# A change to a kernel

A Trainium2 kernel in Tile for eight cores. Each change is traced through the code before it is run; then its result is given, and at the end why.

## The inputs

From the reference program:

~~~python
D_MODEL = 1024
BATCH = 1
SEQ = 256
DEPTH = 1
SSM_WIDTH = D_MODEL // 2
SSM_GROUP = 16
SSM_GROUPS = SSM_WIDTH // SSM_GROUP
SSM_STATE = 64
DT_MIN = 1e-3
DT_MAX = 1e-1
ATTN_HEADS = 8
HEAD_DIM = 64
ATTN_WIDTH = ATTN_HEADS * HEAD_DIM
MOBA_BLOCK = 256
MOBA_TOPK = 3
Q_CHUNK = 16
D_FF = 4 * D_MODEL
RMS_EPS = 1e-6
NEG_INF = -1e30
IN_COLS = SSM_WIDTH + 3 * ATTN_WIDTH + 2 * D_MODEL
kernel_name = "hybrid_s5_moba_gated_block"
_drawn_inputs = setup_float32
def setup_float32(seed: int = 0) -> dict:
    key = jax.random.key(0)
    ks = jax.random.split(key, 24)
    f32 = jnp.float32
    def nrm(k, shape, scale):
        return jax.random.normal(k, shape, f32) * scale
    def gain(k):
        return 1.0 + 0.01 * jax.random.normal(k, (DEPTH, D_MODEL), f32)
    x = jax.random.normal(ks[0], (BATCH, SEQ, D_MODEL), f32)
    lam_re = -0.5 + 0.01 * jax.random.normal(ks[1], (DEPTH, SSM_GROUPS, SSM_STATE), f32)
    lam_im = (math.pi * jnp.arange(SSM_STATE, dtype=f32))[None, None, :] \
        + 0.01 * jax.random.normal(ks[2], (DEPTH, SSM_GROUPS, SSM_STATE), f32)
    log_dt = jax.random.uniform(ks[3], (DEPTH, SSM_GROUPS), f32,
                                minval=math.log(DT_MIN), maxval=math.log(DT_MAX))
    return {
        "x": x,
        "g_pre_mix": gain(ks[4]),
        "w_in": nrm(ks[5], (DEPTH, D_MODEL, IN_COLS), D_MODEL ** -0.5),
        "lam_re": lam_re,
        "lam_im": lam_im,
        "log_dt": log_dt,
        "b_re": nrm(ks[6], (DEPTH, SSM_GROUPS, SSM_STATE, SSM_GROUP), (2 * SSM_GROUP) ** -0.5),
        "b_im": nrm(ks[7], (DEPTH, SSM_GROUPS, SSM_STATE, SSM_GROUP), (2 * SSM_GROUP) ** -0.5),
        "c_re": nrm(ks[8], (DEPTH, SSM_GROUPS, SSM_GROUP, SSM_STATE), (2 * SSM_STATE) ** -0.5),
        "c_im": nrm(ks[9], (DEPTH, SSM_GROUPS, SSM_GROUP, SSM_STATE), (2 * SSM_STATE) ** -0.5),
        "d_skip": nrm(ks[10], (DEPTH, SSM_WIDTH), 1.0),
        "w_glu": nrm(ks[11], (DEPTH, SSM_WIDTH, SSM_WIDTH), SSM_WIDTH ** -0.5),
        "b_glu": nrm(ks[12], (DEPTH, SSM_WIDTH), 0.01),
        "w_branch_a": nrm(ks[13], (DEPTH, SSM_WIDTH, D_MODEL), SSM_WIDTH ** -0.5),
        "w_branch_b": nrm(ks[14], (DEPTH, ATTN_WIDTH, D_MODEL), ATTN_WIDTH ** -0.5),
        "w_out": nrm(ks[15], (DEPTH, D_MODEL, D_MODEL), D_MODEL ** -0.5),
        "g_post_mix": gain(ks[16]),
        "g_pre_ffn": gain(ks[17]),
        "w_ff1": nrm(ks[18], (DEPTH, D_MODEL, D_FF), D_MODEL ** -0.5),
        "w_ff2": nrm(ks[19], (DEPTH, D_FF, D_MODEL), D_FF ** -0.5),
        "g_post_ffn": gain(ks[20]),
    }
def setup_float32(seed=0):
    import zlib
    import numpy as np
    out = dict(_drawn_inputs(seed))
    spreads = {}
    factors = {'g_pre_mix': 5.971,
     'lam_re': 200.0,
     'b_glu': 62.422,
     'g_post_mix': 200.0,
     'g_pre_ffn': 200.0,
     'g_post_ffn': 200.0,
     'lam_im': 35.56,
     'log_dt': 40.056,
     'b_re': 50.28,
     'b_im': 50.416,
     'c_re': 50.008,
     'c_im': 49.168}
    for name, (base, spread) in spreads.items():
        noise = np.random.default_rng([zlib.crc32(name.encode()), seed]).standard_normal(out[name].shape)
        drawn = base * np.exp(spread * noise) if base else spread * noise
        out[name] = __import__('jax').numpy.asarray(drawn.astype(out[name].dtype))
    for name, factor in factors.items():
        out[name] = (out[name] * factor).astype(out[name].dtype)
    return out
def setup_inputs():
    return {k: jnp.asarray(v).astype(jnp.bfloat16) for k, v in setup_float32(0).items()}
~~~

## The kernel

This version passes the check below.

~~~python
import math
import concourse.bass as bass
from concourse import mybir
ALL = ("core_a", "core_b", "hbm")
BF = mybir.dt.bfloat16
F32 = mybir.dt.float32
F32R = mybir.dt.float32r
F16 = mybir.dt.float16
I32 = mybir.dt.int32
OP = mybir.AluOpType
ACTF = mybir.ActivationFunctionType
GROUP = [list(range(8))]
NEG = -1e30
EPS = 1e-6
MAGIC = 12582912.0
TWO_PI = 6.2831849
def input_shard_spec():
    cols = (None, None, ALL)
    return {
        "lam_re": (None, ALL, None),
        "lam_im": (None, ALL, None),
        "log_dt": (None, ALL),
        "b_re": (None, ALL, None, None),
        "b_im": (None, ALL, None, None),
        "c_re": (None, ALL, None, None),
        "c_im": (None, ALL, None, None),
        "d_skip": (None, ALL),
        "w_branch_a": cols,
        "w_branch_b": cols,
        "w_out": (None, ALL, None),
        "g_post_mix": (None, None),
        "w_ff1": cols,
        "w_ff2": (None, ALL, None),
    }
def kernel(tc, ins, outs):
    nc = tc.nc
    V, A, G, T, SP = nc.vector, nc.scalar, nc.gpsimd, nc.tensor, nc.sync
    out = outs[0][0]
    with (
        tc.sbuf_pool(name="sb", bufs=1) as sb,
        tc.psum_pool(name="ps", bufs=7) as psp,
        tc.psum_pool(name="pw", bufs=1) as pwp,
        tc.manual_schedule(),
    ):
        def bank(shape, dtype=F32, name="bank"):
            return psp.tile(shape, dtype, name=name, tag="bank")
        def t(shape, dtype=F32, name="t"):
            return sb.tile(shape, dtype, name=name, tag=name)
        def bc(ap, axis, shape):
            return ap.unsqueeze(axis).to_broadcast(shape)
        xn = t([128, 2, 1024], BF, "xn")
        xs = ins["x"][0].rearrange("(j t) d -> t j d", t=4)
        lr = t([128, 2], BF, "lr")
        li = t([128, 2], BF, "li")
        gpre_b = t([128, 8], BF, "gpre_b")
        ldt4 = t([128, 4], BF, "ldt4")
        bre = t([128, 2, 16], BF, "bre")
        bim = t([128, 2, 16], BF, "bim")
        A.preload_act_table(ACTF.Sin)
        cnat = t([64, 2, 64], BF, "cnat")
        SP.dma_start(out=xn[:, 0, :], in_=xs[0:2])
        SP.dma_start(out=xn[:, 1, :], in_=xs[2:4])
        A.dma_start(out=li[:], in_=ins["lam_im"][0].rearrange("(i g) p -> (g p) i", g=2))
        A.dma_start(out=lr[:], in_=ins["lam_re"][0].rearrange("(i g) p -> (g p) i", g=2))
        A.dma_start(out=bre[:], in_=ins["b_re"][0].rearrange("(i g) p h -> (g p) i h", g=2))
        A.dma_start(out=bim[:], in_=ins["b_im"][0].rearrange("(i g) p h -> (g p) i h", g=2))
        G.dma_start(out=ldt4[:], in_=ins["log_dt"][0:1].to_broadcast([128, 4]))
        G.dma_start(out=gpre_b[:], in_=ins["g_pre_mix"][0].rearrange("(p f) -> p f", f=8))
        pid = SP.partition_id()
        win = ins["w_in"][0].rearrange("(p f) (c n) -> p f c n", f=8, n=512)
        wqk = t([128, 8, 2, 64], BF, "wqk")
        wsv = t([128, 8, 2, 64], BF, "wsv")
        SP.dma_start(out=wsv[:], in_=win[:, :, 0:4:3, bass.ds(pid * 64, 64)])
        SP.dma_start(out=cnat[:, 0, :], in_=ins["c_re"][0].rearrange("g h p -> (g h) p"))
        SP.dma_start(out=cnat[:, 1, :], in_=ins["c_im"][0].rearrange("g h p -> (g h) p"))
        dsk_b = t([64, 1], BF, "dsk_b")
        SP.dma_start(out=dsk_b[:], in_=ins["d_skip"].rearrange("o c -> c o"))
        SP.dma_start(out=wqk[:], in_=win[:, :, 1:3, bass.ds(pid * 64, 64)])
        wing = ins["w_in"][0].rearrange("(p f) (c n) -> p f c n", f=8, n=1024)
        wg = t([128, 8, 2, 128], BF, "wg")
        SP.dma_start(out=wg[:], in_=wing[:, :, 2:4, bass.ds(pid * 128, 128)])
        wglu = t([128, 4, 512], BF, "wglu")
        SP.dma_start(out=wglu[:], in_=ins["w_glu"][0].rearrange("(p f) n -> p f n", f=4))
        bglu = t([128, 512], BF, "bglu")
        SP.dma_start(out=bglu[:], in_=ins["b_glu"][0:1].to_broadcast([128, 512]))
        wbb = t([128, 4, 128], BF, "wbb")
        SP.dma_start(out=wbb[:], in_=ins["w_branch_b"][0].rearrange("(p f) n -> p f n", f=4))
        wba = t([128, 4, 128], BF, "wba")
        SP.dma_start(out=wba[:], in_=ins["w_branch_a"][0].rearrange("(p f) n -> p f n", f=4))
        wo = t([128, 1024], BF, "wo")
        SP.dma_start(out=wo[:], in_=ins["w_out"][0])
        xo = t([128, 256], BF, "xo")
        gmo = t([128, 256], BF, "gmo")
        gfo = t([128, 256], BF, "gfo")
        gms = ins["g_post_mix"][0].rearrange("(c f) -> c f", c=4).unsqueeze(0).to_broadcast([32, 4, 256])
        gfs = ins["g_post_ffn"][0].rearrange("(c f) -> c f", c=4).unsqueeze(0).to_broadcast([32, 4, 256])
        SP.dma_start(
            out=xo[:],
            in_=ins["x"][0].rearrange("(a r t) (c f) -> r a t c f", a=2, r=8, c=4)[bass.ds(pid, 1)],
        )
        SP.dma_start(out=gmo[:], in_=gms)
        SP.dma_start(out=gfo[:], in_=gfs)
        gpo = t([128, 256], BF, "gpo")
        gps = ins["g_pre_ffn"][0].rearrange("(c f) -> c f", c=4).unsqueeze(0).to_broadcast([32, 4, 256])
        SP.dma_start(out=gpo[:], in_=gps)
        w1 = t([128, 4, 2, 512], BF, "w1")
        w1s = ins["w_ff1"][0].rearrange("(c b p) n -> b p c n", b=2, p=128)
        SP.dma_start(out=w1[:, 0:2, 0, :], in_=w1s[0][:, 0:2, :])
        w2 = t([128, 4, 1024], BF, "w2")
        w2s = ins["w_ff2"][0].rearrange("(m p) n -> p m n", p=128)
        warm = t([128, 512], BF, "warm")
        V.memset(warm[:], 0.0)
        warm_ps = pwp.tile([128, 512], F32, name="warm_ps")
        def warmup(n, cols=256):
            for _ in range(n):
                T.matmul(warm_ps[:, 0:cols], warm[:, 0:128], warm[:, 0:cols], start=True, stop=True)
        warmup(20)
        ident = t([128, 128], BF, "ident")
        V.memset(ident[:], 1.0)
        G.affine_select(ident[:], ident[:], [[-1, 128]], OP.is_equal, 0.0, base=0, channel_multiplier=1)
        mean128 = t([128, 128], BF, "mean128")
        V.memset(mean128[:], 1.0 / 128)
        mneg = t([128, 2], F32, "mneg")
        V.memset(mneg[:], -0.5)
        ecst = t([128, 2], F32, "ecst")
        V.memset(ecst[:], math.e)
        hpi = t([128, 1], F32, "hpi")
        V.memset(hpi[:], math.pi / 2)
        pcol = t([128, 1], I32, "pcol")
        mv_i = t([128, 72], I32, "mv_i")
        krow = t([128, 256], I32, "krow")
        G.iota(pcol[:], [[0, 1]], base=0, channel_multiplier=1)
        G.iota(mv_i[:, 0:8], [[1, 8]], base=0, channel_multiplier=0)
        G.iota(mv_i[:, 8:72], [[4, 64]], base=0, channel_multiplier=0)
        G.iota(krow[:], [[1, 4], [4, 64]], base=0, channel_multiplier=0)
        prow = t([128, 256], I32, "prow")
        G.iota(prow[:], [[1, 256]], base=0, channel_multiplier=0)
        ctb = t([128, 2, 192], BF, "ctb")
        G.memset(ctb[:], 0.0)
        mag = t([128, 5, 2], F32, "mag")
        V.memset(mag[:, 0, :], 1.0)
        st = t([128, 2, 2, 65], BF, "st")
        V.memset(st[:, :, :, 0:1], 0.0)
        rt = t([128, 2, 2, 64], F32, "rt")
        V.memset(rt[:, :, :, 0:1], 0.0)
        epsc = t([128, 2], F32, "epsc")
        V.memset(epsc[:, 0:1], EPS)
        pw = t([128, 2, 576], BF, "pw")
        V.memset(pw[:], 0.0)
        qw = t([128, 2, 576], BF, "qw")
        V.memset(qw[:], 0.0)
        identh = t([128, 128], F16, "identh")
        V.tensor_copy(identh[:], ident[:])
        qtok = t([128, 4], I32, "qtok")
        qtok_f = t([128, 4], F32, "qtok_f")
        V.tensor_scalar(qtok[:, 0:1], pcol[:], 31, 2, op0=OP.bitwise_and, op1=OP.logical_shift_left)
        V.tensor_scalar(qtok[:, 1:2], pcol[:], 5, None, op0=OP.logical_shift_right)
        V.tensor_scalar(qtok[:, 2:3], pcol[:], 16, None, op0=OP.bitwise_and)
        mv = t([128, 72], F32, "mv")
        V.tensor_copy(mv[:], mv_i[:])
        V.tensor_copy(qtok_f[:, 0:3], qtok[:, 0:3])
        cmask = t([128, 2], F32, "cmask")
        V.tensor_add(qtok_f[:, 0:1], qtok_f[:, 0:1], qtok_f[:, 1:2])
        V.tensor_scalar(cmask[:, 1:2], qtok_f[:, 2:3], 1.0 / 16, None, op0=OP.mult)
        V.tensor_scalar(qtok_f[:, 1:2], qtok_f[:, 0:1], 128.0, None, op0=OP.add)
        V.tensor_scalar(cmask[:, 0:1], cmask[:, 1:2], -1.0, 1.0, op0=OP.mult, op1=OP.add)
        ldt = t([128, 2], F32, "ldt")
        for g in range(2):
            V.tensor_copy(ldt[64 * g : 64 * g + 64, :], ldt4[64 * g : 64 * g + 64, g::2])
        def band(dst_name, src, width, msk):
            o_i = t([128, width], I32, dst_name + "_i")
            V.tensor_scalar(o_i[:], src, msk, None, op0=OP.bitwise_and)
            o_f = t([128, width], F32, dst_name)
            V.tensor_copy(o_f[:], o_i[:])
            return o_f
        dt = t([128, 2], F32, "dt")
        G.tensor_tensor(dt[:], ecst[:], ldt[:], OP.pow)
        limv = t([128, 2, 8], F32, "limv")
        for i in range(2):
            V.tensor_scalar(limv[:, i, :], mv[:, 0:8], li[:, i : i + 1], 1 / (2 * math.pi), op0=OP.mult, op1=OP.mult)
        d2 = t([128, 2], F32, "d2")
        V.tensor_mul(d2[:], li[:], li[:])
        mask = t([128, 2, 256], BF, "mask")
        for a in range(2):
            V.tensor_scalar(mask[:, a, :], krow[:], qtok_f[:, a : a + 1], NEG, op0=OP.is_gt, op1=OP.mult)
        ss = t([128, 2], F32, "ss")
        ms = t([128, 2], F32, "ms")
        rstd = t([128, 2], F32, "rstd")
        junk = t([128, 1024], BF, "junk")
        junk2 = t([128, 1024], BF, "junk2")
        A.activation(junk[:], xn[:, 0, :], ACTF.Square, accum_out=ss[:, 0:1])
        A.activation(junk2[:], xn[:, 1, :], ACTF.Square, accum_out=ss[:, 1:2])
        xs_ = t([128, 2, 1024], F16, "xs_")
        def mean(a):
            if a == 0:
                V.tensor_scalar(ms[:, 0:1], ss[:, 0:1], 1.0 / 1024, EPS, op0=OP.mult, op1=OP.add)
            else:
                A.activation(ms[:, 1:2], ss[:, 1:2], ACTF.Identity, bias=epsc[:, 0:1], scale=1.0 / 1024)
            G.tensor_tensor(rstd[:, a : a + 1], ms[:, a : a + 1], mneg[:, 0:1], OP.pow)
        def normed(a):
            V.tensor_scalar(xs_[:, a, :], xn[:, a, :], rstd[:, a : a + 1], None, op0=OP.mult)
        gpre = t([128, 8], F32, "gpre")
        args = t([128, 2, 8], F32, "args")
        V.tensor_mul(args[:], limv[:], bc(dt[:], 2, [128, 2, 8]))
        mean(0)
        ld = t([128, 2], F32, "ld")
        V.tensor_mul(ld[:], lr[:], dt[:])
        thd = t([128, 2], F32, "thd")
        V.scalar_tensor_tensor(thd[:], li[:], 1 / (2 * math.pi), dt[:], OP.mult, OP.mult)
        rns = t([128, 2, 8], F32, "rns")
        V.tensor_scalar(rns[:], args[:], MAGIC, MAGIC, op0=OP.add, op1=OP.subtract)
        den = t([128, 2], F32, "den")
        V.tensor_mul(den[:], lr[:], lr[:])
        V.tensor_sub(args[:], args[:], rns[:])
        V.tensor_add(den[:], den[:], d2[:])
        aabs = t([128, 2, 8], F32, "aabs")
        V.scalar_tensor_tensor(aabs[:], args[:], -1.0, args[:], OP.mult, OP.max)
        V.tensor_copy(gpre[:], gpre_b[:])
        rden = t([128, 2], F32, "rden")
        V.reciprocal(rden[:], den[:])
        G.tensor_tensor(mag[:, 1, :], ecst[:], ld[:], OP.pow)
        normed(0)
        mean(1)
        lrd = t([128, 2], F32, "lrd")
        lid = t([128, 2], F32, "lid")
        V.tensor_mul(lrd[:], lr[:], rden[:])
        V.tensor_mul(lid[:], li[:], rden[:])
        S3 = [128, 2, 16]
        bl = t([128, 2, 2, 16], F32, "bl")
        tm = t([128, 2, 2, 16], F32, "tm")
        V.tensor_mul(mag[:, 2, :], mag[:, 1, :], mag[:, 1, :])
        V.tensor_mul(bl[:, 0], bre[:], bc(lrd[:], 2, S3))
        V.tensor_mul(mag[:, 3:5, :], mag[:, 1:3, :], bc(mag[:, 2, :], 1, [128, 2, 2]))
        V.tensor_mul(tm[:, 0], bim[:], bc(lid[:], 2, S3))
        G.tensor_mul(bl[:, 1], bim[:], bc(lrd[:], 2, S3))
        G.tensor_mul(tm[:, 1], bre[:], bc(lid[:], 2, S3))
        G.tensor_sub(bl[:, 1], bl[:, 1], tm[:, 1])
        normed(1)
        V.tensor_add(bl[:, 0], bl[:, 0], tm[:, 0])
        xpa = bank([128, 4, 256], F16, "xpa")
        xpb = bank([128, 4, 256], F16, "xpb")
        xp = [xpa[:, k] for k in range(4)] + [xpb[:, k] for k in range(4)]
        for a in range(2):
            for k in (0, 4, 1, 5, 2, 6, 3, 7):
                T.transpose(xp[k][:, 128 * a : 128 * a + 128], xs_[:, a, k::8], identh[:])
            warmup(4, 128)
        trs = t([128, 2, 2, 8], F32, "trs")
        A.activation(trs[:, 0], args[:], ACTF.Sin, scale=TWO_PI)
        A.activation(trs[:, 1], aabs[:], ACTF.Sin, bias=hpi[:, 0:1], scale=-TWO_PI)
        xh = t([128, 8, 256], F16, "xh")
        def x_out(k, eng):
            if eng is A:
                A.activation(xh[:, k, :], xp[k], ACTF.Copy, scale=gpre[:, k : k + 1])
            else:
                V.tensor_scalar(xh[:, k, :], xp[k], gpre[:, k : k + 1], None, op0=OP.mult)
        arg0 = t([128, 2, 64], F32, "arg0")
        for i in range(2):
            A.activation(arg0[:, i, :], mv[:, 8:72], ACTF.Copy, scale=thd[:, i : i + 1])
        cexp = t([64, 2, 2, 64], BF, "cexp")
        for g in range(2):
            A.activation(cexp[:, :, g, :], cnat[:], ACTF.Copy, scale=cmask[0:64, g : g + 1])
        ct_ps = bank([128, 2, 64], BF, "ct_ps")
        for c in range(2):
            T.transpose(ct_ps[:, c, :], cexp[:, c].rearrange("p g q -> p (g q)"), ident[0:64, 0:64])
        ct = t([128, 2, 2, 32], F32, "ct")
        x_out(0, A)
        x_out(1, A)
        x_out(2, A)
        x_out(3, A)
        A.copy(ct[:, 0].rearrange("p i h -> p (i h)"), ct_ps[:, 0])
        A.mul(ct[:, 1].rearrange("p i h -> p (i h)"), ct_ps[:, 1], -1.0)
        ar = t([128, 2, 5], F32, "ar")
        ai = t([128, 2, 5], F32, "ai")
        wr = t([128, 2, 4], F32, "wr")
        wi = t([128, 2, 4], F32, "wi")
        magv = mag[:].rearrange("p m i -> p i m")
        V.tensor_mul(ar[:], magv, trs[:, 1, :, 0:5])
        V.tensor_mul(ai[:], magv, trs[:, 0, :, 0:5])
        V.tensor_sub(wr[:], ar[:, :, 1:5], ar[:, :, 0:4])
        V.tensor_sub(wi[:], ai[:, :, 1:5], ai[:, :, 0:4])
        S16 = [128, 2, 4, 16]
        tq = [t(S16, F32, f"tq{j}") for j in range(4)]
        b_r, b_i = bc(bl[:, 0], 2, S16), bc(bl[:, 1], 2, S16)
        w_r, w_i = bc(wr[:], 3, S16), bc(wi[:], 3, S16)
        def blk(tile_, c, lo, hi, off, width):
            v = tile_[lo:hi, c, :].rearrange("p (i s) -> p i s", i=2)[:, :, 0:256]
            return v.rearrange("p i (m x) -> p i m x", m=4)[:, :, :, off : off + width]
        def p_prod(c, eng):
            eng.tensor_tensor(tq[2 * c][:], w_r, (b_r, b_i)[c], OP.mult)
            eng.tensor_tensor(tq[2 * c + 1][:], w_i, (b_i, b_r)[c], OP.mult)
        def p_sum(c, eng):
            for g in range(2):
                lo, hi = 64 * g, 64 * g + 64
                eng.tensor_tensor(
                    blk(pw, c, lo, hi, 16 * g, 16),
                    tq[2 * c][lo:hi],
                    tq[2 * c + 1][lo:hi],
                    OP.subtract if c == 0 else OP.add,
                )
        arg = t([128, 2, 64], F32, "arg")
        rn2 = t([128, 2, 64], F32, "rn2")
        aabs2 = t([128, 2, 64], F32, "aabs2")
        p_prod(1, G)
        p_sum(1, G)
        p_prod(0, V)
        p_sum(0, V)
        x_out(4, V)
        x_out(5, V)
        x_out(6, V)
        x_out(7, V)
        V.tensor_scalar(rn2[:], arg0[:], MAGIC, MAGIC, op0=OP.add, op1=OP.subtract)
        V.tensor_sub(arg[:], arg0[:], rn2[:])
        V.scalar_tensor_tensor(aabs2[:], arg[:], -1.0, arg[:], OP.mult, OP.max)
        sv_ps = bank([64, 256], F32, "sv_ps")
        pT = t([128, 2, 2, 2, 128], BF, "pT")
        pt_ps = [bank([128, 2, 2, 128], BF, f"pt_ps{c}") for c in range(2)]
        qk_ps = bank([128, 256], F32, "qk_ps")
        def p_transpose(c):
            for i in range(2):
                for m in range(2):
                    b0 = 256 * i + 128 * m
                    T.transpose(pt_ps[c][:, i, m, :], pw[:, c, b0 : b0 + 128], ident[:])
        def sv_mm(ks):
            for k in ks:
                T.matmul(sv_ps[:], wsv[:, k, 0, :], xh[:, k, :], start=(k == 0), stop=(k == 7))
        sv_mm((0, 1))
        p_transpose(0)
        sv_mm((4, 2, 5, 6, 3, 7))
        p_transpose(1)
        cosb = t([128, 2, 64], F32, "cosb")
        sinb = t([128, 2, 64], F32, "sinb")
        nsinb = t([128, 2, 64], F32, "nsinb")
        A.copy(pT[:, 0], pt_ps[0][:])
        dsk = t([64, 1], F32, "dsk")
        dskd = t([64, 64], BF, "dskd")
        A.copy(dsk[:], dsk_b[:])
        A.activation(dskd[:], ident[0:64, 0:64], ACTF.Copy, scale=dsk[:, 0:1])
        ub2 = t([128, 256], BF, "ub2")
        ub = ub2[0:64, :]
        V.tensor_copy(ub, sv_ps[:])
        A.copy(pT[:, 1], pt_ps[1][:])
        A.activation(cosb[:], aabs2[:], ACTF.Sin, bias=hpi[:, 0:1], scale=-TWO_PI)
        A.activation(sinb[:], arg[:], ACTF.Sin, scale=TWO_PI)
        A.activation(nsinb[:], arg[:], ACTF.Sin, scale=-TWO_PI)
        V.tensor_copy(ub2[64:128, 64:256], ub2[0:64, 0:192])
        for c in range(2):
            V.tensor_copy(ctb[:, c].rearrange("p (i s) -> p i s", i=2)[:, :, 0:32], ct[:, c])
        def qk_mm(ks):
            for k in ks:
                T.matmul(
                    qk_ps[:], wqk[:, k].rearrange("p q c -> p (q c)"), xh[:, k, :], start=(k == 0), stop=(k == 7)
                )
        qk_mm(range(4))
        vv = bank([128, 2, 2, 64], F32, "vv")
        kw_ps = bank([64, 4, 64], F32, "kw_ps")
        for c in range(2):
            for i in range(2):
                for m in range(2):
                    T.matmul(
                        vv[:, i, c, :],
                        pT[:, c, i, m, :],
                        ub2[:, 192 - 128 * m : 256 - 128 * m],
                        start=(m == 0),
                        stop=(m == 1),
                    )
        qk_mm(range(4, 8))
        for c in range(2):
            G.tensor_copy(rt[:, :, c, 1:64], bc(mag[:, 4, :], 2, [128, 2, 63]))
        S4 = [128, 2, 4, 32]
        c_r, c_n = bc(ct[:, 0], 2, S4), bc(ct[:, 1], 2, S4)
        a_r1, a_i1 = bc(ar[:, :, 1:5], 3, S4), bc(ai[:, :, 1:5], 3, S4)
        tz = [t(S4, F32, f"tz{j}") for j in range(4)]
        t1 = t([128, 2, 2, 64], F32, "t1")
        t2 = t([128, 2, 2, 64], F32, "t2")
        ws_ = t([128, 2, 2, 64], F32, "ws_")
        u1 = t([128, 2, 2, 64], F32, "u1")
        u2 = t([128, 2, 2, 64], F32, "u2")
        flat = lambda x: x[:].rearrange("p i c j -> p (i c j)")
        G.tensor_mul(tz[0][:], a_r1, c_r)
        G.tensor_mul(tz[1][:], a_i1, c_n)
        V.tensor_mul(t1[:], vv[:], bc(cosb[:], 2, [128, 2, 2, 64]))
        V.tensor_mul(t2[:, :, 0, :], vv[:, :, 1, :], sinb[:])
        V.scalar_tensor_tensor(t2[:, :, 1, :], vv[:, :, 0, :], -1.0, sinb[:], OP.mult, OP.mult)
        V.tensor_add(t1[:], t1[:], t2[:])
        V.tensor_tensor_scan(flat(ws_), flat(rt), flat(t1), 0.0, OP.mult, OP.add)
        G.tensor_add(blk(qw, 0, 0, 128, 0, 32), tz[0][:], tz[1][:])
        G.tensor_mul(tz[2][:], a_r1, c_n)
        G.tensor_mul(tz[3][:], a_i1, c_r)
        G.tensor_sub(blk(qw, 1, 0, 128, 0, 32), tz[2][:], tz[3][:])
        def halves(x):
            return x.rearrange("p a (t j) -> p t a j", t=4)
        def from_chunks(x):
            return x.rearrange("p (t a j) -> p t a j", t=4, a=2)
        qf = t([64, 2, 128], F32R, "qf")
        kf = t([64, 256], F32R, "kf")
        vn = t([128, 2, 64], BF, "vn")
        kw = t([64, 4, 64], BF, "kw")
        gt = []
        s_ps = [bank([128, 256], F32, f"s_ps{a}") for a in range(2)]
        for a in range(2):
            T.matmul(s_ps[a][:], ident[:], mask[:, a], start=True, stop=False)
        for d in range(4):
            for j, (i, c) in enumerate(((0, 0), (0, 1), (1, 0), (1, 1))):
                T.matmul(
                    kw_ps[:, d, :],
                    pw[:, c, 256 * i + 64 * d : 256 * i + 64 * d + 64],
                    ctb[:, c, 64 * i : 64 * i + 64],
                    start=(j == 0),
                    stop=(j == 3 and d > 0),
                )
            if d == 0:
                T.matmul(kw_ps[:, 0, :], ident[0:64, 0:64], dskd[:], start=False, stop=True)
        A.mul(halves(qf[:]), from_chunks(qk_ps[0:64, :]), 0.125)
        A.copy(kf[:], qk_ps[64:128, :])
        A.preload_act_table(ACTF.Exp)
        A.copy(kw[:], kw_ps[:])
        for a in range(2):
            T.matmul(s_ps[a][:], qf[:, a, :], kf[:], start=False, stop=True)
        pn = []
        for a in range(2):
            nb = t([128, 1], F32, f"nb{a}")
            V.tensor_reduce(nb[:], s_ps[a][:], axis=mybir.AxisListType.X, op=OP.max, negate=True)
            pe = t([128, 256], F32, f"pe{a}")
            sm = t([128, 1], F32, f"sm{a}")
            A.activation(pe[:], s_ps[a][:], ACTF.Exp, bias=nb[:, 0:1], accum_out=sm[:, 0:1])
            pn.append((pe, sm))
        A.preload_act_table(ACTF.Gelu_apprx_tanh)
        v_ps = bank([128, 2, 64], F32, "v_ps")
        for a in range(2):
            for k in range(8):
                T.matmul(
                    v_ps[:, a, :], xh[:, k, 128 * a : 128 * a + 128], wsv[:, k, 1, :], start=(k == 0), stop=(k == 7)
                )
        V.tensor_mul(u1[:], ws_[:], bc(cosb[:], 2, [128, 2, 2, 64]))
        V.tensor_mul(u2[:, :, 0, :], ws_[:, :, 1, :], sinb[:])
        G.tensor_mul(u2[:, :, 1, :], ws_[:, :, 0, :], nsinb[:])
        V.tensor_sub(st[:, :, :, 1:65], u1[:], u2[:])
        g_ps = []
        def gate_mm(q, ks):
            if len(g_ps) == q:
                g_ps.append(bank([128, 256], F32, f"g_ps{q}"))
            for k in ks:
                T.matmul(g_ps[q][:], wg[:, k, q, :], xh[:, k, :], start=(k == 0), stop=(k == 7))
        def gate_act(q):
            gh = t([128, 2, 128], F32, f"gh{q}")
            A.activation(halves(gh[:]), from_chunks(g_ps[q][:]), ACTF.Tanh, scale=0.5)
            gt.append(gh)
        gate_mm(0, range(8))
        y_ps = bank([64, 256], F32, "y_ps")
        for d in range(4):
            T.matmul(
                y_ps[:, 64 * d : 256],
                kw[:, d, :],
                ub[:, 0 : 256 - 64 * d],
                start=(d == 0),
                stop=True,
                skip_group_check=(d > 0),
            )
        gl = []
        def glu_bias():
            b_ = bank([128, 2, 128], F32, "gl")
            pair = len(gl) % 2
            gl.append(b_)
            for u in range(2):
                T.matmul(b_[:, u, :], bglu[:, 2 * pair + u :: 4], mean128[:], start=(u == 0), stop=False, skip_group_check=True)
        for c in range(2):
            for i in range(2):
                for tt in range(4):
                    T.matmul(
                        y_ps[:, 64 * tt : 64 * tt + 64],
                        qw[:, c, 256 * i + 64 * tt : 256 * i + 64 * tt + 64],
                        st[:, i, c, 0:64],
                        start=False,
                        stop=True,
                        skip_group_check=True,
                    )
        ga = t([128, 2, 128], F32, "ga")
        gb = t([128, 2, 128], F32, "gb")
        mg = t([128, 2, 128], BF, "mg")
        def merged(a):
            V.tensor_tensor(
                mg[:, a, :].rearrange("p (j t) -> p t j", t=4),
                ga[:, a, :].rearrange("p (t j) -> p t j", t=4),
                gb[:, a, :].rearrange("p (t j) -> p t j", t=4),
                OP.add,
            )
        def mix(a, lo, width):
            b_ = bank([128, width], F32, "mx")
            T.matmul(b_[:], mg[:, a, :], wo[:, lo : lo + width], start=True, stop=True)
            return b_
        vall = t([128, 2, 4, 128], BF, "vall")
        yball = t([128, 2, 4, 128], BF, "yball")
        with tc.collective(replica_groups=GROUP, shared_outs=[vall[:], yball[:]], sems=4) as cc:
            rv, ry = cc.sems[0:2], cc.sems[2:4]
            def spread_out(dst, src, sems, a):
                return cc.remote_dma_broadcast_einops(
                    dst[:, a],
                    src[:, a],
                    remote_sem=sems[a],
                    repeat="R (q f) t -> S (R q) f t",
                    sizes=dict(q=16, f=4),
                )
            vs = t([64, 2, 128], BF, "vs")
            for a in range(2):
                A.activation(halves(vs[:])[:, :, a], from_chunks(y_ps[:])[:, :, a], ACTF.Gelu_apprx_tanh)
            nv = [spread_out(vall, vs, rv, a) for a in range(2)]
            gate_act(0)
            def load_w1(b, c0, n=2):
                G.memset(w1[0:1, c0 : c0 + n, b, 0:1], 0.0)
                SP.dma_start(out=w1[:, c0 : c0 + n, b, :], in_=w1s[b][:, c0 : c0 + n, :])
            def load_w2(m, n=1):
                G.memset(w2[0:1, m : m + n, 0:1], 0.0)
                SP.dma_start(out=w2[:, m : m + n, :], in_=w2s[:, m : m + n, :])
            ya = t([128, 2, 4, 128], BF, "ya")
            tg = t([128, 2, 4, 128], BF, "tg")
            def glu(a, pair, us=(0, 1)):
                for u in us:
                    for f in range(4):
                        T.matmul(
                            gl[2 * a + pair][:, u, :],
                            wglu[:, f, 2 * pair + u :: 4],
                            vall[:, a, f, :],
                            start=False,
                            stop=(f == 3),
                            skip_group_check=True,
                        )
            def glu_act(a, pair):
                A.activation(tg[:, a, 2 * pair : 2 * pair + 2, :], gl[2 * a + pair][:], ACTF.Tanh, scale=0.5)
            def glu_mul(a, pair):
                f = slice(2 * pair, 2 * pair + 2)
                V.scalar_tensor_tensor(ya[:, a, f, :], tg[:, a, f, :], 1.0, vall[:, a, f, :], OP.add, OP.mult)
            pTs = t([128, 2, 2, 128], BF, "pTs")
            ybs = t([64, 2, 128], BF, "ybs")
            def probs(a):
                pe, sm = pn[a]
                rs = t([128, 1], F32, f"rs{a}")
                V.reciprocal(rs[:], sm[:])
                pn_ = t([128, 256], BF, f"pn{a}")
                V.tensor_scalar(pn_[:], pe[:], rs[:, 0:1], None, op0=OP.mult)
                return pn_
            def probs_t(a, pn_):
                for kk in range(2):
                    T.transpose(pT_ps[a][:, kk, :], pn_[:, 128 * kk : 128 * kk + 128], ident[:])
            def values(a):
                yb_ps = bank([64, 128], F32, "yb_ps")
                for kk in range(2):
                    T.matmul(yb_ps[:], vn[:, kk, :], pTs[:, a, kk, :], start=(kk == 0), stop=(kk == 1))
                return yb_ps
            def branch(w, src, a, name):
                b_ = bank([128, 128], F32, name)
                for f in range(4):
                    T.matmul(b_[:], w[:, f, :], src[:, a, f, :], start=(f == 0), stop=(f == 3))
                return b_
            def gated(dst, gate, src, a):
                V.scalar_tensor_tensor(dst[:, a, :], gate[:, a, :], 1.0, src[:], OP.add, OP.mult)
            gate_mm(1, range(2))
            pT_ps = [bank([128, 2, 128], BF, f"pT_ps{a}") for a in range(2)]
            pns = [probs(0), probs(1)]
            V.tensor_copy(vn[:], v_ps[:])
            probs_t(0, pns[0])
            probs_t(1, pns[1])
            for a in range(2):
                V.tensor_copy(pTs[:, a], pT_ps[a][:])
            gate_mm(1, range(2, 5))
            glu_bias()
            glu_bias()
            yb = [values(0)]
            A.mul(ybs[:, 0], yb[0][:], 2.0)
            ny = [spread_out(yball, ybs, ry, 0)]
            yb.append(values(1))
            A.mul(ybs[:, 1], yb[1][:], 2.0)
            ny.append(spread_out(yball, ybs, ry, 1))
            load_w1(0, 2)
            load_w1(1, 0, 4)
            p124 = band("p124", pcol[:], 1, 124)
            r124 = band("r124", prow[:, 0:128], 128, 124)
            p15 = band("p15", pcol[:], 1, 15)
            bsum = t([128, 128], F32, "bsum")
            V.tensor_scalar(bsum[:], r124[:], p124[:, 0:1], None, op0=OP.is_equal)
            V.tensor_scalar(p15[:], p15[:], 4.0, 127.0, op0=OP.mult, op1=OP.add)
            spread = t([128, 256], BF, "spread")
            V.tensor_scalar(spread[:], prow[:], p15[:, 0:1], None, op0=OP.is_equal)
            cc.wait_inc(rv[0], nv[0], acquire=[vall[:, 0]])
            glu(0, 0)
            glu(0, 1)
            glu_act(0, 0)
            glu_act(0, 1)
            gate_mm(1, range(5, 8))
            gate_act(1)
            glu_mul(0, 0)
            glu_mul(0, 1)
            zcol = t([128, 1], F32, "zcol")
            bsr = t([128, 128], F32R, "bsr")
            gpf = t([128, 2, 4], F32, "gpf")
            gmp = t([128, 2, 4], F32, "gmp")
            cc.wait_inc(ry[0], ny[0], acquire=[yball[:, 0]])
            b0 = branch(wbb, yball, 0, "b_ps0")
            gated(gb, gt[1], b0, 0)
            glu_bias()
            cc.wait_inc(rv[1], nv[1], acquire=[vall[:, 1]])
            glu(1, 0, (0,))
            a0 = branch(wba, ya, 0, "a_ps0")
            gated(ga, gt[0], a0, 0)
            glu(1, 0, (1,))
            glu_act(1, 0)
            glu_bias()
            merged(0)
            glu(1, 1)
            glu_act(1, 1)
            mx = [mix(0, 256 * q, 256) for q in range(4)]
            g_t = bank([128, 2, 2, 4], F32, "g_t")
            for i, g_ in enumerate((gpo, gmo)):
                for b in range(2):
                    T.matmul(
                        g_t[:, i, b, :],
                        g_[:, 128 * b : 128 * b + 128],
                        ident[:, 0:4],
                        start=(i == 0 and b == 0),
                        stop=True,
                        skip_group_check=True,
                    )
            glu_mul(1, 0)
            cc.wait_inc(ry[1], ny[1], acquire=[yball[:, 1]])
        def send(cc, sem, part, rcv, a, evac, scale):
            lo, hi = evac[0][2], evac[-1][2] + evac[-1][1].shape[1]
            for eng, src, at in evac:
                dst = part[:, a, at : at + src.shape[1]]
                if eng is A:
                    A.mul(dst, src, scale)
                else:
                    V.tensor_scalar(dst, src, scale, None, op0=OP.mult)
            n = cc.remote_dma_broadcast_einops(
                rcv[:, a, lo:hi],
                part[:, a, lo:hi],
                remote_sem=sem,
                rearrange="R (S t) f -> S (R t) f",
                sizes=dict(t=16),
            )
            return sem, n, rcv[:, a, lo:hi]
        def arrived(cc, sent):
            for sem in dict.fromkeys(s for s, _, _ in sent):
                cc.wait_inc(
                    sem, sum(i for s, i, _ in sent if s is sem), acquire=[ap for s, _, ap in sent if s is sem]
                )
        def half(a):
            return slice(64 * a, 64 * a + 64)
        def summed(rcv, a, bk, qs=range(4)):
            if not bk:
                bk.append(bank([128, 256], F32, "sum_ps"))
            for q in qs:
                off = 127 - 64 * a - q
                T.matmul(
                    bk[0][:],
                    spread[:, off : off + 128],
                    rcv[:, a, 256 * q : 256 * q + 256],
                    start=(q == 0),
                    stop=(q == 3),
                )
            return bk[0][half(a), :]
        def square_sum(so, jk, src, rows, **kw_):
            with nc.allow_low_precision(reason="summed in f32, rounded once for the matmul over the quarters"):
                A.activation(jk[rows, :], src, ACTF.Square, accum_out=so[rows, 0:1], **kw_)
        def sums_col(name):
            so = t([128, 1], F32R, name)
            V.tensor_copy(so[:], zcol[:])
            return so
        def token_sum(so, p, at):
            T.matmul(p[:, at : at + 2], bsr[:], so[:].to_broadcast([128, 2]), start=(at == 0), stop=True, skip_group_check=True)
            return p
        def rsqrt(r, p, eps, scale=1.0 / 1024):
            A.activation(r, p, ACTF.Abs_reciprocal_sqrt, bias=eps, scale=scale)
        mrcv = t([128, 2, 1024], BF, "mrcv")
        hall = t([128, 2, 2, 8, 64], BF, "hall")
        with tc.collective(replica_groups=GROUP, shared_outs=[mrcv[:], hall[:]], sems=8) as cc:
            mpart = t([128, 2, 1024], BF, "mpart")
            b1 = branch(wbb, yball, 1, "b_ps1")
            x_ps = bank([128, 2, 128], F32, "x_ps")
            for b in range(2):
                T.matmul(
                    x_ps[:, b, :],
                    xo[:, 128 * b : 128 * b + 128],
                    ident[:],
                    start=(b == 0),
                    stop=True,
                    skip_group_check=True,
                )
            def mix_send0(q, eng):
                return send(cc, cc.sems[q // 3], mpart, mrcv, 0, [(eng, mx[q][:], 256 * q)], 0.25)
            n = [mix_send0(0, A), mix_send0(1, V), mix_send0(2, A)]
            glu_mul(1, 1)
            n.append(mix_send0(3, A))
            xT = t([128, 2, 2, 64], F32, "xT")
            def xT_op(b):
                V.tensor_tensor(
                    xT[:, b].rearrange("p a (c t) -> p a c t", c=4),
                    x_ps[:, b].rearrange("p (a t c) -> p a c t", a=2, c=4),
                    gpf[:, b].unsqueeze(1).unsqueeze(3).to_broadcast([128, 2, 4, 16]),
                    OP.mult,
                )
            gated(gb, gt[1], b1, 1)
            V.tensor_copy(gpf[:], g_t[:, 0])
            A.preload_act_table_set("abs_reciprocal_sqrt_and_small")
            load_w2(0)
            a1 = branch(wba, ya, 1, "a_ps1")
            warmup(1)
            xT_op(0)
            gated(ga, gt[0], a1, 1)
            merged(1)
            xT_op(1)
            V.tensor_mul(gmp[:], g_t[:, 1], gpf[:])
            def mix_send1(q, m_, eng):
                return send(cc, cc.sems[2 + q // 3], mpart, mrcv, 1, [(eng, m_[:], 256 * q)], 0.25)
            som = t([128, 1], F32R, "som")
            Mg = t([128, 256], F32, "Mg")
            jm = t([128, 256], BF, "jm")
            rrow = t([128, 2], F32, "rrow")
            ho = t([128, 256], F32, "ho")
            mTg = t([128, 2, 2, 4, 16], F32, "mTg")
            sqT = t([128, 2, 2, 4, 16], BF, "sqT")
            hm = t([128, 2, 64], F32, "hm")
            hT = t([128, 2, 2, 64], BF, "hT")
            rm, mT, nh, M_ps = [], [], [], []
            def mix_cols(a):
                arrived(cc, (n[:4], n[4:])[a])
                mT.append(bank([128, 2, 4, 16], F32, "mT"))
                for c in range(4):
                    for b in range(2):
                        at = 256 * c + 128 * b
                        T.matmul(
                            mT[a][:, b, c, :],
                            mrcv[:, a, at : at + 128],
                            spread[:, 127:191:4],
                            start=(b == 0 and c == 0),
                            stop=True,
                            skip_group_check=True,
                        )
                A.activation(sqT[:, a], mT[a][:], ACTF.Square)
            def mix_gain(a):
                V.tensor_tensor(mTg[:, a], mT[a][:], gmp[:].unsqueeze(3).to_broadcast([128, 2, 4, 16]), OP.mult)
            def mix_rms(a):
                p = bank([128, 16], F32, "ms_ps")
                for i in range(8):
                    T.matmul(p[:], mean128[:], sqT[:, a, i // 4, i % 4, :], start=(i == 0), stop=(i == 7))
                rm.append(t([128, 16], F32, f"rm{a}"))
                rsqrt(rm[a][:], p[:], epsc[:, 0:1], 1.0 / 8)
            def mix_rows(a):
                if a == 0:
                    M_ps.append(bank([128, 256], F32, "sum_ps"))
                for q in range(4):
                    off = 127 - 64 * a - q
                    T.matmul(
                        M_ps[0][:],
                        spread[:, off : off + 128],
                        mrcv[:, a, 256 * q : 256 * q + 256],
                        start=(a == 0 and q == 0),
                        stop=(a == 1 and q == 3),
                    )
            def h_rows():
                square_sum(som, jm, M_ps[0][:], slice(0, 128))
                V.tensor_mul(Mg[:], M_ps[0][:], gmo[:])
            def h_rows_end():
                rsqrt(rrow[:], token_sum(som, bank([128, 2], F32, "mr_ps"), 0)[:], epsc[:, 0:1])
                V.scalar_tensor_tensor(ho[:], Mg[:], rrow[:, 0:1], xo[:], OP.mult, OP.add)
            def h_send(a):
                for b in range(2):
                    V.tensor_tensor(
                        hm[:, b].rearrange("p (c t) -> p c t", c=4),
                        mTg[:, a, b],
                        rm[a][:].unsqueeze(1).to_broadcast([128, 4, 16]),
                        OP.mult,
                    )
                for b in range(2):
                    V.tensor_add(hT[:, a, b], hm[:, b], xT[:, b, a])
                    nh.append(
                        cc.remote_dma_broadcast_einops(
                            hall[:, a, b], hT[:, a, b], remote_sem=cc.sems[4 + 2 * a + b], repeat="R p n -> S p R n"
                        )
                    )
            f_ps = []
            def hall_wait(j):
                cc.wait_inc(cc.sems[4 + j], nh[j], acquire=[hall[:, j // 2, j % 2]])
            def ff1_mm(a, b, ms=range(4)):
                if len(f_ps) == a:
                    f_ps.append(bank([128, 4, 128], F32, f"f_ps{a}"))
                for m in ms:
                    for c in range(4):
                        T.matmul(
                            f_ps[a][:, m, :],
                            w1[:, c, b, 128 * m : 128 * m + 128],
                            hall[:, a, b].rearrange("p r (c t) -> p c r t", c=4)[:, c],
                            start=(b == 0 and m == 0 and c == 0),
                            stop=(b == 1 and c == 3),
                            skip_group_check=True,
                        )
            mix_cols(0)
            mx = [mix(1, 256 * q, 256) for q in range(4)]
            n += [mix_send1(q, mx[q], (V, A, A)[q]) for q in range(3)]
            mix_gain(0)
            mix_rms(0)
            n.append(mix_send1(3, mx[3], V))
            mix_rows(0)
            warmup(3)
            h_send(0)
            V.memset(zcol[:], 0.0)
            V.tensor_copy(bsr[:], bsum[:])
            load_w2(1)
            mix_cols(1)
            mix_rows(1)
            mix_gain(1)
            mix_rms(1)
            hall_wait(0)
            ff1_mm(0, 0)
            h_send(1)
            load_w2(2, 2)
            h_rows()
            hall_wait(1)
            ff1_mm(0, 1)
            h_rows_end()
            for j in (2, 3):
                hall_wait(j)
        frcv = t([128, 2, 1024], BF, "frcv")
        oall = t([128, 8, 256], BF, "oall")
        orow = out.rearrange("(a r t) d -> a t r d", a=2, r=8)
        with tc.collective(replica_groups=GROUP, shared_outs=[frcv[:], oall[:]], sems=8) as cc:
            fsem, osem = cc.sems[0:4], cc.sems[4:8]
            hid = t([128, 2, 4, 128], BF, "hid")
            rl = t([128, 2, 4, 128], BF, "rl")
            def ff1_act(a):
                A.activation(rl[:, a], f_ps[a][:], ACTF.Relu)
                V.tensor_mul(hid[:, a], rl[:, a], rl[:, a])
            def ff2(a, lo, width):
                b_ = bank([128, width], F32, f"fx_{a}{lo}")
                for m in range(4):
                    T.matmul(b_[:], hid[:, a, m, :], w2[:, m, lo : lo + width], start=(m == 0), stop=(m == 3))
                return b_
            jf = t([128, 256], BF, "jf")
            sof = [sums_col("sof0"), sums_col("sof1")]
            soh = t([128, 1], F32R, "soh")
            rf = t([128, 2], F32, "rf")
            v2 = t([128, 1], F32, "v2")
            ev = t([128, 1], F32, "ev")
            Fg = t([128, 256], F32, "Fg")
            ob = t([128, 256], BF, "ob")
            fpart = t([128, 2, 1024], BF, "fpart")
            ff1_act(0)
            square_sum(soh, jf, ho[:], slice(0, 128))
            ff1_mm(1, 0)
            ff1_mm(1, 1)
            ff1_act(1)
            fx = [ff2(0, 0, 512), ff2(0, 512, 512)]
            n = [
                send(cc, fsem[0], fpart, frcv, 0, [(V, fx[0][:], 0)], 1.0),
                send(cc, fsem[0], fpart, frcv, 0, [(A, fx[1][:], 512)], 1.0),
            ]
            fx = [ff2(1, 0, 512), ff2(1, 512, 256), ff2(1, 768, 128), ff2(1, 896, 128)]
            n.append(send(cc, fsem[1], fpart, frcv, 1, [(V, fx[0][:], 0)], 1.0))
            n.append(send(cc, fsem[2], fpart, frcv, 1, [(V, fx[1][:], 512)], 1.0))
            n.append(send(cc, fsem[2], fpart, frcv, 1, [(A, fx[2][:], 768)], 1.0))
            n.append(send(cc, fsem[3], fpart, frcv, 1, [(A, fx[3][:], 896)], 1.0))
            no, rows = [], []
            F_bank = [[], []]
            F_ps = []
            def gain(a):
                r_ = half(a)
                V.tensor_mul(Fg[r_, :], F_ps[a], gfo[r_, :])
            def rms(a):
                p = token_sum(sof[a], bank([128, 2], F32, "ms_ps"), 0)
                rsqrt(rf[half(a), :], p[half(a), :], ev[half(a), 0:1])
            def out_send(a):
                r_ = half(a)
                V.scalar_tensor_tensor(ob[r_, :], Fg[r_, :], rf[r_, 0:1], ho[r_, :], OP.mult, OP.add)
                for u in range(2):
                    j = slice(64 * a + 32 * u, 64 * a + 32 * u + 32)
                    sem = osem[len(no)]
                    inc = cc.remote_dma_broadcast_einops(oall[j], ob[j], remote_sem=sem, repeat="R p f -> S p R f")
                    no.append((sem, inc, oall[j]))
                    rows.append(j)
            arrived(cc, n[:2])
            F_ps.append(summed(frcv, 0, F_bank[0]))
            square_sum(sof[0], jf, F_ps[0], half(0))
            hs_ps = token_sum(soh, bank([128, 2], F32, "hs_ps"), 0)
            V.tensor_scalar(v2[:], hs_ps[:, 0:1], 1.0 / 1024, EPS, op0=OP.mult, op1=OP.add)
            V.scalar_tensor_tensor(ev[:], v2[:], EPS, v2[:], OP.mult, OP.mult)
            gain(0)
            arrived(cc, n[2:3])
            F_ps.append(summed(frcv, 1, F_bank[1], (0, 1)))
            arrived(cc, n[3:5])
            summed(frcv, 1, F_bank[1], (2,))
            rms(0)
            arrived(cc, n[5:])
            summed(frcv, 1, F_bank[1], (3,))
            square_sum(sof[1], jf, F_ps[1], half(1))
            out_send(0)
            gain(1)
            rms(1)
            out_send(1)
            arrived(cc, no)
        for u, j in enumerate(rows):
            a, t0, nt = j.start // 64, j.start % 64 // 4, (j.stop - j.start) // 4
            (A, SP)[u // 2].dma_start(
                out=orow[a][t0 : t0 + nt].rearrange("t r (c f) -> (t c) r f", c=4), in_=oall[j]
            )
~~~

## The check

Each version is built for the chip and then run in the instruction-level simulator with its race detector on. The run must end, and the outputs must be finite and agree with the reference within bounds. A version can fail by a data race, a semaphore race, a deadlock, NaN or inf, wrong values, a read of memory that it has not written, or a refusal by the build. The simulator fills memory that was never written with NaN and refuses most reads of bytes that still belong to an earlier tile. Tile gives a tile its slot at its first write; tiles of one tag take their slots in the order in which the code first writes them, while other ready work may be reordered; a deadlock over slots is found when the kernel is built. The race detector takes semaphore waits and drains, with what follows from them, as order. Queue order serves between TensorE's matmuls and transposes, except in the row-tile case below; on another engine it does not order a compute instruction's write after an earlier compute instruction's read, whatever the distance. It also counts as data races, when nothing orders them, two engines on one PSUM bank and 32-partition quadrant, reads included; two matmuls from different row tiles of one tiling mode into one bank and quadrant; and two Pool instructions in which different Q7 cores both read or both write the same 16 partitions, the cores being counted from each operand's start partition. A wait on an engine's compute instruction covers its earlier compute instructions. Most reads of SBUF or PSUM bytes last written under another tensor's name are refused, padding included.

## Change 1, to the kernel above

~~~diff
--- before.py
+++ after.py
@@ -181,28 +181,29 @@
         d2 = t([128, 2], F32, "d2")
         V.tensor_mul(d2[:], li[:], li[:])
         mask = t([128, 2, 256], BF, "mask")
-        for a in range(2):
-            V.tensor_scalar(mask[:, a, :], krow[:], qtok_f[:, a : a + 1], NEG, op0=OP.is_gt, op1=OP.mult)
         ss = t([128, 2], F32, "ss")
         ms = t([128, 2], F32, "ms")
         rstd = t([128, 2], F32, "rstd")
         junk = t([128, 1024], BF, "junk")
         junk2 = t([128, 1024], BF, "junk2")
-        A.activation(junk[:], xn[:, 0, :], ACTF.Square, accum_out=ss[:, 0:1])
-        A.activation(junk2[:], xn[:, 1, :], ACTF.Square, accum_out=ss[:, 1:2])
+        sv = t([128, 2], F32, "sv")
+        for a, jk in ((0, junk), (1, junk2)):
+            A.activation(jk[:, 0:768], xn[:, a, 0:768], ACTF.Square, accum_out=ss[:, a : a + 1])
+        def squares(a):
+            x_ = xn[:, a, 768:1024]
+            V.scalar_tensor_tensor((junk, junk2)[a][:, 768:1024], x_, 1.0, x_, OP.mult, OP.mult, accum_out=sv[:, a : a + 1])
+            V.tensor_scalar(sv[:, a : a + 1], sv[:, a : a + 1], 1024 * EPS, None, op0=OP.add)
+        squares(0)
         xs_ = t([128, 2, 1024], F16, "xs_")
         def mean(a):
-            if a == 0:
-                V.tensor_scalar(ms[:, 0:1], ss[:, 0:1], 1.0 / 1024, EPS, op0=OP.mult, op1=OP.add)
-            else:
-                A.activation(ms[:, 1:2], ss[:, 1:2], ACTF.Identity, bias=epsc[:, 0:1], scale=1.0 / 1024)
-            G.tensor_tensor(rstd[:, a : a + 1], ms[:, a : a + 1], mneg[:, 0:1], OP.pow)
+            G.tensor_scalar(rstd[:, a : a + 1], ss[:, a : a + 1], sv[:, a : a + 1], -0.5, op0=OP.add, op1=OP.pow)
         def normed(a):
-            V.tensor_scalar(xs_[:, a, :], xn[:, a, :], rstd[:, a : a + 1], None, op0=OP.mult)
+            V.tensor_scalar(xs_[:, a, :], xn[:, a, :], rstd[:, a : a + 1], 32.0, op0=OP.mult, op1=OP.mult)
         gpre = t([128, 8], F32, "gpre")
         args = t([128, 2, 8], F32, "args")
         V.tensor_mul(args[:], limv[:], bc(dt[:], 2, [128, 2, 8]))
         mean(0)
+        squares(1)
         ld = t([128, 2], F32, "ld")
         V.tensor_mul(ld[:], lr[:], dt[:])
         thd = t([128, 2], F32, "thd")
@@ -350,6 +351,8 @@
                 T.matmul(
                     qk_ps[:], wqk[:, k].rearrange("p q c -> p (q c)"), xh[:, k, :], start=(k == 0), stop=(k == 7)
                 )
+        for a in range(2):
+            V.tensor_scalar(mask[:, a, :], krow[:], qtok_f[:, a : a + 1], NEG, op0=OP.is_gt, op1=OP.mult)
         qk_mm(range(4))
         vv = bank([128, 2, 2, 64], F32, "vv")
         kw_ps = bank([64, 4, 64], F32, "kw_ps")
~~~

### Trace

1. The diff, in its order.
   - The two `mask[:, a, :]` writes on VectorE leave their early place (tile `mask`, bf16 [128, 2, 256]; inputs `krow` and `qtok_f`).
   - The ScalarE squares shrink to columns 0:768 of `junk`/`junk2`; `accum_out` stays in `ss[:, a]`.
   - New tile `sv` (fp32 [128, 2], tag `sv`), new function `squares(a)` with two VectorE instructions, called as `squares(0)` at once and `squares(1)` after `mean(0)`.
   - `mean(a)` loses its V or A instruction on `ms`; the GpSimd `tensor_tensor` pow becomes a `tensor_scalar` with add then pow.
   - `normed(a)` gains an immediate, 32.0.
   - The mask loop returns after `qk_mm` is defined, before `qk_mm(range(4))`.
   - No PSUM bank, semaphore name or collective is touched.

2. Does the algebra still give the RMS factor? Before: rstd = (S/1024 + EPS)^-0.5, where S is the sum over 1024 columns. After: `ss` holds S over 0:768, and `sv` holds S over 768:1024 plus `1024 * EPS`. `rstd` = (S + 1024·EPS)^-0.5. Since (S/1024 + EPS)^-0.5 = 32·(S + 1024·EPS)^-0.5, the factor 32.0 in `normed` restores it. With x of unit spread, S is about 1024, `rstd` about 1/32 and the product about x. The fp16 output `xs_` sees the same magnitudes as before, and the intermediate x·rstd stays in the engine's fp32. The slices 0:768 and 768:1024 cover 768 + 256 = 1024 columns once each.

3. Is the accumulator instruction sound? `V.scalar_tensor_tensor((junk, junk2)[a][:, 768:1024], x_, 1.0, x_, OP.mult, OP.mult, accum_out=sv[:, a : a + 1])` computes (x·1.0)·x over [128, 256]. Both tensor inputs are the same SBUF slice, starting at partition 0, so their quadrants agree and the two-quadrant hang described in the Trainium skill (VectorE: DVE Perf Modes) has no subject. The output is bf16 in SBUF and the accumulator fp32, so the sum is not stored in low precision. A product-type accumulation would spoil the value, but the printed lines give no reduction operator; the meaning they use is a sum, as for `accum_out` on the Square activations. That point stays a small uncertainty.

4. Are the bytes of `sv` ordered? For a = 0 the accumulator writes `sv[:, 0]`, then `V.tensor_scalar(sv[:, a : a + 1], sv[:, a : a + 1], 1024 * EPS, None, op0=OP.add)` reads and rewrites it. The skill's VectorE page warns that an adjacent read of a [P,1] statistic can be stale without a wait. Here the dependency lies in named operands, `accum_out` as an output and `sv` as an input, and the framework derives its semaphore from those; no critical section suppresses it. Next `mean(0)` on GpSimd reads `sv[:, 0]` after that rewrite: a cross-engine read after write, again through a named operand. For a = 1 the same chain runs on column 1, bytes 4 to 7, disjoint from column 0, so the GpSimd read of column 0 beside VectorE's write of column 1 does not overlap.

5. Is `sv` written before each read? `squares(0)` stands directly after its definition, ahead of `mean(0)`. `squares(1)` stands right after `mean(0)`; `mean(1)` comes after `normed(0)`. Both columns are ready under the name `sv`. `ss[:, 0]` and `ss[:, 1]` come from the two activations ahead of both calls.

6. Do `junk` and `junk2` collide across engines? ScalarE writes bytes 0 to 1535 of each row, VectorE bytes 1536 to 2047. These are separate byte ranges in SBUF, where the bank rule of PSUM has no part. Neither tile is read later. `xn` is read by both engines and written only by its DMAs, one per a; each new read of `xn[:, a, 768:1024]` needs a wait on that load, derived from the slice.

7. Is the GpSimd instruction legal? `G.tensor_scalar(rstd[:, a : a + 1], ss[:, a : a + 1], sv[:, a : a + 1], -0.5, op0=OP.add, op1=OP.pow)` has an SBUF tensor, one fp32 [128, 1] pointer scalar, one immediate and an SBUF output. GpSimd touches no PSUM here. `OP.pow` already runs on this engine at `dt` and `mag[:, 1, :]`. The base is ss + sv, at least 1024·EPS, about 1e-3, so positive: no NaN from the power. All operands start at partition 0, so each Q7 core serves its own 16 partitions; the neighbours (`dt` before, `mag[:, 1, :]` after) do likewise and write other tiles.

8. What went with the removed lines? `ms` is still named by `t(...)` but has no write, so it never takes a slot and has no reader; the later `ms=range(4)` is a parameter. `mneg` is written and no longer read, which harms nothing. `epsc[:, 0:1]` is still written by `V.memset(epsc[:, 0:1], EPS)` and read by `rsqrt`; the ScalarE wait formerly taken at the Identity activation is instead required at that first later read and follows from its bias operand.

9. Does the moved mask arrive in time? Inputs: `krow` (GpSimd iota) and `qtok_f` columns 0 and 1, finished early by `tensor_add` and `tensor_scalar(... 128.0 ...)`. Each tile has its own tag with one buffer, and no later line rewrites them. The only reader is `T.matmul(s_ps[a][:], ident[:], mask[:, a], start=True, stop=False)`, below `vv`, the `kw_ps` allocation, `qk_mm(range(4, 8))` and the scan chain in program order. So both a = 0 and a = 1 are written first. A cycle through VectorE? The mask instructions wait on nothing produced by a later TensorE instruction, while their VectorE predecessors, the `ctb` copies, wait on earlier work. No wait runs backward.

10. VectorE order around `squares(1)`: it needs the second half-load of `xn`; `mean(0)` is on GpSimd and does not hold it. The following `ld` multiplication needs `dt`, which depends on none of this. No loop of waits forms. `normed` takes a pointer scalar plus an immediate, an ordinary two-operation form.

11. Weighing: values agree algebraically, byte ranges are disjoint, and each new read has an earlier write under its own name. The riskiest new access is the GpSimd read of `sv[:, a : a + 1]` after VectorE's accumulator and in-place add; it is closed by `squares(0)` and `squares(1)` preceding the matching `mean` calls, with the dependency visible in the operands. The remaining doubt is the accumulator form of `scalar_tensor_tensor`. The expectation is a pass.

Verdict before the run: it passes the check (chance of passing: 89 in 100).

### Result

The version was refused by the build.

~~~text
AssertionError: tensor_scalar on nc.gpsimd: op0=add and op1=pow must each be one of bypass, add, subtract, mult, max, min, is_equal, is_gt, is_ge, is_le, is_lt, the Pool engine's TENSOR_SCALAR op set (neuron-cc: NCC_IXCG966 "Instruction engine check failed (Pool)"; a bit-vector op pair is a Vector-engine-only form there, NCC_IBIR766). not_equal and the bit-vector ops run on nc.vector.tensor_scalar; divide, pow, mod and abs_max on neither engine's tensor_scalar
~~~

## Trying a fix

The message refuses a `tensor_scalar` on `nc.gpsimd` with op0=add and op1=pow: pow is outside the Pool set it lists, and it adds that neither engine's `tensor_scalar` has pow. The only such call is the changed line in `mean(a)`, `G.tensor_scalar(rstd[:, a : a + 1], ss[:, a : a + 1], sv[:, a : a + 1], -0.5, op0=OP.add, op1=OP.pow)`. The call `mean(0)` reaches it first, and `mean(1)` would fail alike. The accepted powers, `dt`, `mag[:, 1, :]` and the old `rstd`, all use `G.tensor_tensor`. Moving the line to VectorE would therefore not help. A repair can form ss + sv first, then raise it to -0.5 with a `tensor_tensor` against `mneg`, which still holds -0.5. `ms` is still declared and can carry the sum. No other printed `tensor_scalar` uses pow.

~~~diff
--- before.py
+++ after.py
@@ -197,5 +197,6 @@
         xs_ = t([128, 2, 1024], F16, "xs_")
         def mean(a):
-            G.tensor_scalar(rstd[:, a : a + 1], ss[:, a : a + 1], sv[:, a : a + 1], -0.5, op0=OP.add, op1=OP.pow)
+            G.tensor_tensor(ms[:, a : a + 1], ss[:, a : a + 1], sv[:, a : a + 1], OP.add)
+            G.tensor_tensor(rstd[:, a : a + 1], ms[:, a : a + 1], mneg[:, 0:1], OP.pow)
         def normed(a):
             V.tensor_scalar(xs_[:, a, :], xn[:, a, :], rstd[:, a : a + 1], 32.0, op0=OP.mult, op1=OP.mult)
~~~

Both replacements are `tensor_tensor` forms that GpSimd already runs here, and the result stays (ss + sv)^-0.5, restored by 32.0 in `normed`. The power reads `ms` on the same partitions, so the same cores serve both, and the named operands give the order. `ms` takes its small slot again beside the 8 bytes of `sv`. The remaining risk is the accumulator of `scalar_tensor_tensor`: `squares(0)` was built before the refusal, but its sum has not yet been run. Chance of passing: 88 in 100.

The patched version passed the check.

The run confirms that the add and the power, as two GpSimd `tensor_tensor` instructions, build and give values within the bounds; the patched version was not run on a chip. The patch cures the fault for the check and adds no order beyond the data's own. It gives up only the one-instruction form of `mean`: the sum passes through `ms` again. The split squares, the factor 32.0 and the moved mask all stay.

## Why change 1 failed

What an engine may run depends on the instruction and the operation together, not on the operation alone. The rule comes from the message's list for the Pool engine's `tensor_scalar`, in which both operations must stand. No data, slot or semaphore enters into it. Before the change, `mean` kept the scaling and the power apart, and the power ran as a GpSimd `tensor_tensor` with its exponent in `mneg`.

On a chip. The build refuses this version, so no program exists and nothing reaches a chip.

The trace in hindsight. Step 7 went wrong. It asked whether the instruction is legal and took as its support for the power "`OP.pow` already runs on this engine at `dt` and `mag[:, 1, :]`". Those lines are `G.tensor_tensor(dt[:], ecst[:], ldt[:], OP.pow)` and its like: another instruction, with the exponent as a tensor. Support was assumed to belong to the engine instead of to the instruction and operation together. The printed code held a warning. Every power in the kernel before the change is a GpSimd `tensor_tensor`, and constants are filled into tiles for it (`V.memset(mneg[:], -0.5)`, `V.memset(ecst[:], math.e)`), while no `tensor_scalar` there uses `OP.pow`. Step 8 noted that `mneg` was no longer read and passed over the hint. The exact set could be read only from the message. Step 11 put its remaining doubt on the accumulator form of `scalar_tensor_tensor`, which the patched version keeps and which passed.

To carry over. When a change folds an ALU operation into a different instruction, check that operation against that instruction on that engine; `OP.pow` in a GpSimd `tensor_tensor` does not make it legal in `tensor_scalar`.
